# A change to a kernel

A Trainium2 kernel in Tile for eight cores. Each change is traced through the code before it is run; then its result is given, and at the end why.

## The inputs

From the reference program:

~~~python
D_MODEL = 1024
BATCH = 1
SEQ = 512
DEPTH = 2
N_EVEN = (DEPTH + 1) // 2
N_ODD = DEPTH // 2
A_HEADS = 8
A_HEAD_DIM = 64
IDX_HEADS = 4
IDX_DIM = 64
TOPK_MAX = 256
Q_BLOCK = 128
B_HEADS = 4
B_DK = 64
B_DV = 128
GLA_RANK = 16
GLA_TAU = 16.0
GLA_CHUNK = 64
C_WIDTH = D_MODEL
CONV_WIDTH = 31
REL_BUCKETS = 32
REL_MAX_EXACT = 16
REL_MAX_DIST = 128
EPS = 1e-6
A_W = A_HEADS * A_HEAD_DIM
B_KW = B_HEADS * B_DK
B_VW = B_HEADS * B_DV
EVEN_SPLIT = [A_W, A_W, A_W, A_W,
              IDX_HEADS * IDX_DIM, IDX_DIM, IDX_HEADS,
              B_KW, B_KW, B_VW, B_VW, GLA_RANK]
EVEN_COLS = int(sum(EVEN_SPLIT))
ODD_SPLIT = [C_WIDTH, C_WIDTH, C_WIDTH]
ODD_COLS = int(sum(ODD_SPLIT))
MIX_W = A_W + B_VW
kernel_name = "hybrid_dsa_gla_conformer_block"
_drawn_inputs = setup_float32
def setup_float32(seed: int = 0) -> dict:
    key = jax.random.key(0)
    ks = jax.random.split(key, 20)
    f32 = jnp.float32
    nrm = lambda k, shape, s: jax.random.normal(k, shape, f32) * s
    return {
        "x": nrm(ks[0], (BATCH, SEQ, D_MODEL), 1.0),
        "rel_bias": nrm(ks[1], (REL_BUCKETS, A_HEADS), 0.5),
        "norm_even": 1.0 + nrm(ks[2], (N_EVEN, D_MODEL), 0.02),
        "w_in_even": nrm(ks[3], (N_EVEN, D_MODEL, EVEN_COLS), D_MODEL ** -0.5),
        "w_gla_lr": nrm(ks[4], (N_EVEN, GLA_RANK, B_KW), GLA_RANK ** -0.5),
        "b_gla_lr": nrm(ks[5], (N_EVEN, B_KW), 0.1),
        "gla_norm": 1.0 + nrm(ks[6], (N_EVEN, B_DV), 0.02),
        "w_out_even": nrm(ks[7], (N_EVEN, MIX_W, D_MODEL), MIX_W ** -0.5),
        "norm_odd": 1.0 + nrm(ks[8], (N_ODD, D_MODEL), 0.02),
        "w_in_odd": nrm(ks[9], (N_ODD, D_MODEL, ODD_COLS), D_MODEL ** -0.5),
        "conv_w": nrm(ks[10], (N_ODD, CONV_WIDTH, C_WIDTH), CONV_WIDTH ** -0.5),
        "conv_b": nrm(ks[11], (N_ODD, C_WIDTH), 0.02),
        "conv_ln_g": 1.0 + nrm(ks[12], (N_ODD, C_WIDTH), 0.02),
        "conv_ln_b": nrm(ks[13], (N_ODD, C_WIDTH), 0.02),
        "w_out_odd": nrm(ks[14], (N_ODD, C_WIDTH, D_MODEL), C_WIDTH ** -0.5),
        "norm_f": 1.0 + nrm(ks[15], (D_MODEL,), 0.02),
    }
def setup_float32(seed=0):
    import zlib
    import numpy as np
    out = dict(_drawn_inputs(seed))
    spreads = {}
    factors = {'norm_even': 2.949,
     'b_gla_lr': 2.97,
     'gla_norm': 6.568,
     'norm_odd': 6.336,
     'conv_b': 4.409,
     'conv_ln_g': 7.643,
     'conv_ln_b': 8.0,
     'norm_f': 2.864}
    for name, (base, spread) in spreads.items():
        noise = np.random.default_rng([zlib.crc32(name.encode()), seed]).standard_normal(out[name].shape)
        drawn = base * np.exp(spread * noise) if base else spread * noise
        out[name] = __import__('jax').numpy.asarray(drawn.astype(out[name].dtype))
    for name, factor in factors.items():
        out[name] = (out[name] * factor).astype(out[name].dtype)
    return out
def setup_inputs():
    return {k: jnp.asarray(v).astype(jnp.bfloat16) for k, v in setup_float32(0).items()}
~~~

## The kernel

This version passes the check below.

~~~python
import math
from contextlib import ExitStack
import numpy as np
import ml_dtypes
from concourse import mybir
import concourse.bass as bass
from concourse.replica_groups import PhysicalAddress, get_dma_mask_from_physical, logical_to_physical_core_id
BF = mybir.dt.bfloat16
F32 = mybir.dt.float32
I16 = mybir.dt.int16
AF = mybir.ActivationFunctionType
OP = mybir.AluOpType
AX = mybir.AxisListType
ALL = ("core_a", "core_b", "hbm")
GRP = [list(range(8))]
EPS = 1e-6
NEG = -30000.0
def input_shard_spec():
    return {
        "x": (None, ALL, None),
        "conv_w": (None, None, ALL),
        "conv_b": (None, ALL),
    }
def _bucket(d):
    if d < 16:
        return d
    v = np.float32(np.log(np.float32(d) / np.float32(16))) / np.float32(math.log(8.0)) * np.float32(16)
    return min(16 + int(np.float32(v)), 31)
def _consts():
    cb = np.zeros((128, 343), np.float32)
    for j in range(2):
        cb[64 * j : 64 * j + 64, 0:64] = np.arange(64)[:, None] <= np.arange(64)[None, :]
    for hp in range(4):
        for j in range(2):
            for b in range(16):
                cb[32 * hp + 16 * j + b, 167 + 64 * j + 63 - b] = 1.0
    le = lambda t: -(np.arange(64)[:, None] <= np.asarray(t)[None, :]).astype(np.float32)
    t = np.arange(64)
    mid = np.array([15, 47])
    cb[:64, 64:128] = le(t) - le(mid[t // 32])
    cb[:64, 128:130] = le(mid)
    cb[:64, 130:132] = le([63, 63]) - le(mid)
    cb[:64, 132:134] = le([47, 47]) - le(mid)
    cb[:64, 134:135] = le([63])
    cb[:, 135:167] = np.tile(np.eye(32), (4, 1))
    oh = np.zeros((33, 1024), np.float32)
    for u in range(1024):
        d = 511 - u
        oh[32 if d < 0 else _bucket(d), u] = 1.0
    tab = np.zeros((8, 16), np.float32)
    for c in range(8):
        tab[c, :8] = np.arange(8) < c
        tab[c, 8] = 64 * c
        tab[c, 9] = 64 * c - 320
    b16 = lambda a: a.astype(ml_dtypes.bfloat16)
    return b16(cb), b16(oh), tab
def kernel(tc, ins, outs):
    nc = tc.nc
    V, S, G, T = nc.vector, nc.scalar, nc.gpsimd, nc.tensor
    out = outs[0]
    cb_np, oh_np, tab_np = _consts()
    cb_d = nc.inline_tensor(cb_np, name="kc_bf")
    oh_d = nc.inline_tensor(oh_np, name="kc_oh")
    tab_d = nc.inline_tensor(tab_np, name="kc_tab")
    rdram = nc.dram_tensor("relbias_tab", [8, 1024], BF)
    ET = mybir.EngineType
    def gated(inst, dep):
        tc.add_manual_dep(inst.ins, dep.name, mybir.DependencyInfo(mybir.DependencyClass.Sync, mybir.DependencyReason.DATA), reason="queue order")
    with tc.sbuf_pool(name="sb", bufs=1) as P, tc.sbuf_pool(name="sw", bufs=4) as PW, tc.psum_pool(name="psl", bufs=4) as PL, tc.psum_pool(
        name="psa", bufs=4
    ) as PA, tc.manual_schedule(engines={ET.PE, ET.SP, ET.Activation, ET.DVE, ET.Pool}), ExitStack() as es:
        TAGS = {"junk0": "jk", "junk1": "jk", "junk2": "jk"}
        for a, b in (
            ("xg", "thg"),
            ("xh", "tht"),
            ("rl0", "dc"),
            ("rl1", "dg_"),
            ("bias", "nn"),
            ("cp", "sc"),
            ("oh", "x1"),
            ("rsb", "pay"),
            ("xl", "hn1"),
            ("wgb", "vc"),
            ("az", "ln"),
            ("ez", "thl"),
            ("lz", "sl_"),
            ("nz", "xf"),
        ):
            TAGS[a] = TAGS[b] = "sh_" + a
        def st(shape, dt, name):
            if name in ("wk", "wv", "wq", "wqk", "wvb", "wga"):
                return PW.tile(shape, dt, name=name, tag="w8")
            return P.tile(shape, dt, name=name, tag=TAGS.get(name, name))
        def ps(shape, name, dt=F32):
            return PA.tile(shape, dt, name=name, tag="ps")
        def psl(shape, name, dt=F32):
            return PL.tile(shape, dt, name=name, tag="psl")
        kiA = st([64, 8, 64], F32, "kiA")
        kTA = st([128, 8, 256], BF, "kTA")
        vA = st([128, 4, 512], BF, "vA")
        kvA = st([128, 8, 260], BF, "kvA")
        h1x = [st([128, 8, 128], BF, f"h1{j}") for j in range(4)]
        rec = st([128, 8, 128], BF, "rec")
        y0 = st([128, 8, 256], BF, "y0")
        y1 = st([128, 8, 256], BF, "y1")
        for t in (y0, y1):
            G.memset(t[:], 0.0)
        RX = dict(kiA=kiA, kTA=kTA, vA=vA, kvA=kvA, rec=rec, y0=y0, y1=y1)
        RX.update({f"h1{j}": t for j, t in enumerate(h1x)})
        cc = es.enter_context(tc.collective(replica_groups=GRP, shared_outs=[t[:] for t in RX.values()], sems=len(RX)))
        SEM = dict(zip(RX, cc.sems))
        mhalf = st([128, 1], F32, "mhalf")
        V.memset(mhalf[:], -0.5)
        epsc = st([128, 1], F32, "epsc")
        V.memset(epsc[:], EPS)
        S.preload_act_table_set("natural_log_exp_and_others")
        x2 = st([128, 512], BF, "x2")
        nc.sync.dma_start(out=x2[0:64, :], in_=ins["x"][0, :, 0:512])
        S.dma_start(out=x2[64:128, :], in_=ins["x"][0, :, 512:1024])
        vecg = st([8, 128], BF, "vecg")
        S.dma_start(out=vecg[:], in_=ins["norm_even"][0].rearrange("(k p) -> k p", p=128))
        we = ins["w_in_even"][0].rearrange("(k p) n -> p k n", p=128)
        wkw = st([128, 8, 68], BF, "wkw")
        nc.sync.dma_start(out=wkw[:], in_=we[:, :, 2304:2372])
        wqi = st([128, 8, 256], BF, "wqi")
        nc.sync.dma_start(out=wqi[:], in_=we[:, :, 2048:2304])
        cb = st([128, 343], BF, "cb")
        S.dma_start(out=cb[:], in_=cb_d[:, :])
        wglr = st([17, 256], BF, "wglr")
        S.dma_start(out=wglr[0:16, :], in_=ins["w_gla_lr"][0])
        S.dma_start(out=wglr[16:17, :], in_=ins["b_gla_lr"][0:1, :])
        dif = st([128, 256], F32, "dif")
        G.iota(dif[:], [[1, 256]], base=0, channel_multiplier=-1, allow_small_or_imprecise_dtypes=True)
        tb = st([128, 256], F32, "tb")
        for u in range(2):
            sl = slice(64 * u, 64 * u + 64)
            G.iota(tb[sl, :], [[1, 256]], base=1 + 256 * u, channel_multiplier=0, allow_small_or_imprecise_dtypes=True)
        G.tensor_scalar(tb[:], tb[:], -(2.0 ** -110), None, OP.mult)
        idt = st([128, 128], BF, "idt")
        wz = st([128, 512], BF, "wz")
        V.memset(wz[:], 0.0)
        V.tensor_scalar(idt[:], dif[:, 0:128], 0.0, None, OP.is_equal)
        ident = idt[:]
        id32 = st([128, 128], F32, "id32")
        V.tensor_scalar(id32[:], dif[:, 0:128], 0.0, None, OP.is_equal)
        pairm = st([128, 2, 64], F32, "pairm")
        V.tensor_tensor(
            pairm[:], id32[:, 0:64].unsqueeze(1).to_broadcast([128, 2, 64]), id32[:, 64:128].unsqueeze(1).to_broadcast([128, 2, 64]), OP.add
        )
        ones32 = st([64, 128], F32, "ones32")
        V.memset(ones32[:], 1.0)
        def spin(n, name):
            p_ = ps([128, 512], "spin" + name)
            for i in range(n):
                T.matmul(p_[:], lhsT=wz[:, 0:128], rhs=wz[:], start=True, stop=True)
        spin(6, "0")
        pid = nc.sync.partition_id()
        tab = st([128, 16], F32, "tab")
        nc.sync.dma_start(out=tab[:], in_=tab_d[bass.ds(pid, 1), :].to_broadcast([128, 16]))
        relb = st([33, 8], BF, "relb")
        V.memset(relb[32:33, :], NEG)
        G.dma_start(out=relb[0:32, :], in_=ins["rel_bias"][:, :])
        oh = st([33, 1024], BF, "oh")
        G.dma_start(out=oh[:], in_=oh_d[:, :])
        i2 = st([128, 2, 2, 64], BF, "i2")
        i2l = i2[:, 0].rearrange("p a c -> p (a c)")
        i2u = i2[:, 1].rearrange("p a c -> p (a c)")
        tri = cb[:, 0:64]
        rev = cb[:, 167:343]
        cum = cb[0:64, 64:135]
        ones_k = st([128, 128], BF, "ones_k")
        V.memset(ones_k[:], 1.0 / 1024.0)
        def rms_scale(ss, name):
            pt = ps([128, 1], name + "_ps")
            T.matmul(pt[:], lhsT=pairm[:].rearrange("p a t -> p (a t)"), rhs=ss[:], start=True, stop=True)
            ms = st([128, 1], F32, name + "_ms")
            V.tensor_scalar(ms[:], pt[:], 1.0 / 1024.0, EPS, OP.mult, OP.add)
            r = st([128, 1], F32, name + "_r")
            G.tensor_tensor(r[:], ms[:], mhalf[:], OP.pow)
            return r
        def col_bcast(col, n, name):
            d = st([n, n], F32, name + "_d")
            V.tensor_scalar(d[:], id32[0:n, 0:n], col, None, OP.mult)
            pt = ps([128, n], name + "_p")
            T.matmul(pt[:], lhsT=ones32[0:n, :], rhs=d[:], start=True, stop=True)
            return pt
        def gcol(v, base):
            return v[:, base : base + 8].rearrange("p (nh j) -> p j nh", nh=2).unsqueeze(3).to_broadcast([128, 4, 2, 64])
        junk0 = st([128, 512], BF, "junk0")
        ss0 = st([128, 1], F32, "ss0")
        S.activation(junk0[:], x2[:], AF.Square, accum_out=ss0[:])
        pt0 = ps([128, 4, 128], "pt0", BF)
        for j in range(4):
            T.transpose(pt0[:, j, :], x2[:, 128 * j : 128 * j + 128], ident)
        spin(1, "z")
        pv = ps([128, 8], "pv", BF)
        T.transpose(pv[:], vecg[:], ident[0:8, 0:8])
        vg = st([128, 8], F32, "vg")
        V.tensor_copy(vg[:], pv[:])
        xg = st([128, 4, 2, 64], F32, "xg")
        V.tensor_tensor(xg[:], pt0[:].rearrange("p j (nh t) -> p j nh t", nh=2), gcol(vg, 0), OP.mult)
        r0 = rms_scale(ss0, "r0")
        spin(3, "a")
        xh = st([128, 4, 2, 64], BF, "xh")
        S.copy(xh[:], xg[:])
        xl = st([128, 4, 2, 64], BF, "xl")
        V.tensor_tensor(xl[:], xg[:], xh[:], OP.subtract)
        pr0 = col_bcast(r0[0:64, :], 64, "r0b")
        rbc = st([128, 64], F32, "rbc")
        S.copy(rbc[:], pr0[:])
        def hk(k):
            return hT[:, k % 4, k // 4, :]
        def proj_T(dst_ps, w, c0, m):
            for k in range(8):
                T.matmul(dst_ps, lhsT=w[:, k, c0 : c0 + m], rhs=hk(k), start=(k == 0), stop=(k == 7))
        def xparts():
            for a, xt in enumerate((xh, xl)):
                for k in range(8):
                    yield a * 8 + k, k, xt[:, k % 4, k // 4, :]
        pki = ps([64, 64], "pki")
        for i, k, xk in xparts():
            T.matmul(pki[:], lhsT=wkw[:, k, 0:64], rhs=xk, start=(i == 0), stop=(i == 15))
        kiT = st([64, 64], F32, "kiT")
        t_ki = V.tensor_tensor(kiT[:], pki[:], rbc[0:64, :], OP.mult).ins
        cc.remote_dma_broadcast_einops(kiA[:], kiT[:], remote_sem=SEM["kiA"], repeat="R p f -> S p R f")
        cc.wait_inc(SEM["kiA"], 16, acquire=[kiA[:]])
        hT = st([128, 4, 2, 64], BF, "hT")
        G.tensor_tensor(
            hT[:].rearrange("p j n t -> p (j n) t"), xg[:].rearrange("p j n t -> p (j n) t"), rbc[:].unsqueeze(1).to_broadcast([128, 8, 64]), OP.mult
        )
        cp = st([128, 256], F32, "cp")
        for u in range(2):
            sl = slice(64 * u, 64 * u + 64)
            V.tensor_scalar(cp[sl, :], dif[sl, :], tab[sl, 8 + u : 9 + u], -1.0e30, OP.is_gt, OP.mult)
        V.tensor_tensor(cp[:], cp[:], tb[:], OP.add)
        pqi = ps([64, 4, 64], "pqi")
        for h in range(4):
            for i, k, xk in xparts():
                T.matmul(pqi[:, h, :], lhsT=wqi[:, k, 64 * h : 64 * h + 64], rhs=xk, start=(i == 0), stop=(i == 15))
        qiT = st([64, 4, 64], F32, "qiT")
        S.copy(qiT[:], pqi[:])
        pw = ps([128, 4], "pw")
        for j in range(2):
            for i, k, xk in xparts():
                T.matmul(pw[64 * j : 64 * j + 64, :], lhsT=xk, rhs=wkw[:, k, 64:68], start=(i == 0), stop=(i == 15))
        wcol = st([128, 4], F32, "wcol")
        V.tensor_copy(wcol[:], pw[:])
        wd = st([128, 2, 64], F32, "wd")
        for pr in range(2):
            for j in range(2):
                sl = slice(64 * j, 64 * j + 64)
                V.tensor_scalar(wd[sl, pr, :], ident[sl, 64 * j : 64 * j + 64], wcol[sl, 2 * pr + j : 2 * pr + j + 1], None, OP.mult)
        def wload(name, c0, dep=None):
            w = st([128, 8, 512], BF, name)
            d = nc.sync.dma_start(out=w[:], in_=we[:, :, c0 : c0 + 512])
            if dep is not None:
                gated(d, dep)
            return w
        wgb = st([128, 8, 528], BF, "wgb")
        nc.sync.dma_start(out=wgb[:], in_=we[:, :, 3396:3924])
        wqk = st([128, 8, 512], BF, "wqk")
        nc.sync.dma_start(out=wqk[:, 0:1], in_=we[:, 0:1, 2372:2884])
        gated(nc.sync.dma_start(out=wqk[:, 1:8], in_=we[:, 1:8, 2372:2884]), t_ki)
        wvb = wload("wvb", 2884)
        wk = wload("wk", 512)
        kif = kiA[:].rearrange("p r t -> p (r t)")
        cum32 = st([64, 71], F32, "cum32")
        G.tensor_copy(cum32[:], cum)
        G.memset(i2[:], 0.0)
        for j in range(2):
            sl = slice(64 * j, 64 * j + 64)
            G.tensor_copy(i2[sl, j], ident[sl, sl].unsqueeze(1).to_broadcast([64, 2, 64]))
        lrT = st([17, 64], BF, "lrT")
        G.memset(lrT[:], 1.0)
        sf = [st([128, 2, 16], F32, f"sf{i}") for i in range(4)]
        for t in sf:
            G.memset(t[:], 0.0)
        plr = ps([16, 64], "plr")
        proj_T(plr[:], wgb, 512, 16)
        S.copy(lrT[0:16, :], plr[:])
        pz = ps([64, 256], "pz")
        rl, psc = [], []
        for pr in range(2):
            pc_ = ps([128, 512], f"psc{pr}")
            T.matmul(pc_[:], lhsT=qiT[:, 2 * pr : 2 * pr + 2, :].rearrange("p h t -> p (h t)"), rhs=kif, start=True, stop=True)
            r = st([128, 512], F32, f"rl{pr}")
            if pr == 0:
                S.activation(r[:], pc_[:], AF.Relu)
            else:
                V.tensor_scalar(r[:], pc_[:], 0.0, None, OP.max)
            rl.append(r)
        T.matmul(pz[:], lhsT=lrT[:], rhs=wglr[:], start=True, stop=True)
        pscore = ps([128, 256], "pscore")
        for pr in range(2):
            for u in range(2):
                T.matmul(
                    pscore[64 * u : 64 * u + 64, :],
                    lhsT=wd[:, pr, :],
                    rhs=rl[pr][:, 256 * u : 256 * u + 256],
                    start=(pr == 0),
                    stop=(pr == 1),
                    skip_group_check=True,
                )
            if pr == 0:
                T.matmul(pscore[:], lhsT=id32[:], rhs=cp[:], start=False, stop=False, skip_group_check=True)
        vec = st([57, 128], BF, "vec")
        G.dma_start(out=vec[0:8, :], in_=ins["norm_odd"][0].rearrange("(k p) -> k p", p=128))
        G.dma_start(out=vec[8:16, :], in_=ins["conv_ln_g"][0].rearrange("(k p) -> k p", p=128))
        G.dma_start(out=vec[16:24, :], in_=ins["conv_ln_b"][0].rearrange("(k p) -> k p", p=128))
        G.dma_start(out=vec[24:25, :], in_=ins["gla_norm"][0:1, :])
        G.dma_start(out=vec[25:26, :], in_=ins["conv_b"][0:1, :])
        G.dma_start(out=vec[26:57, :], in_=ins["conv_w"][0])
        az = st([64, 256], F32, "az")
        S.activation(az[:], pz[:], AF.Abs)
        ez = st([64, 256], F32, "ez")
        S.activation(ez[:], az[:], AF.Exp, scale=-1.0)
        nz = st([64, 256], F32, "nz")
        S.activation(nz[:], pz[:], AF.Relu, scale=-1.0)
        lz = st([64, 256], F32, "lz")
        S.activation(lz[:], ez[:], AF.Ln, bias=1.0)
        work = st([128, 256], F32, "work")
        sc = st([128, 256], F32, "sc")
        srt = st([128, 16, 8], F32, "srt")
        for b in range(16):
            srct = pscore if b == 0 else work
            V.max(srt[:, b, :], srct[:])
            if b < 15:
                V.match_replace(out=work[:], in_to_replace=srt[:, b, :], in_values=srct[:], imm_value=-3.0e38)
            if b == 0:
                S.copy(sc[:], pscore[:])
        srf = srt[:].rearrange("p b e -> p (b e)")
        swp = st([128, 128], F32, "swp")
        V.tensor_copy(swp[0:64, :], srf[64:128, ::-1])
        V.tensor_copy(swp[64:128, :], srf[0:64, ::-1])
        top = st([128, 128], F32, "top")
        V.tensor_tensor(top[:], srf, swp[:], OP.max)
        thr = st([128, 1], F32, "thr")
        V.tensor_reduce(thr[:], top[:], AX.X, OP.min)
        pen = st([128, 256], BF, "pen")
        V.tensor_scalar(pen[:], sc[:], thr[:], NEG, OP.is_lt, OP.mult)
        rsb = st([8, 1024], BF, "rsb")
        for n2 in range(2):
            pr8 = ps([8, 512], f"pr8{n2}")
            T.matmul(pr8[:], lhsT=relb[:], rhs=oh[:, 512 * n2 : 512 * n2 + 512], start=True, stop=True)
            S.copy(rsb[:, 512 * n2 : 512 * n2 + 512], pr8[:])
        wq = wload("wq", 0)
        nc.sync.dma_start(out=rdram[:, :], in_=rsb[:])
        wv = wload("wv", 1024)
        bias = st([128, 560], BF, "bias")
        nc.sync.dma_start(out=bias[:], in_=bass.AP(rdram, pid * (-64) + 448, [[1024, 8], [1, 16], [1, 560]]))
        pbc = ps([128, 2, 71], "pbc")
        for hp in range(2):
            for z, zt in enumerate((nz, lz)):
                T.matmul(pbc[:, hp, :], lhsT=zt[:, 128 * hp : 128 * hp + 128], rhs=cum32[:], start=(z == 0), stop=(z == 1))
        dm = st([128, 2, 64], F32, "dm")
        S.copy(dm[:], pbc[:, :, 0:64])
        dmk = st([128, 2, 64], F32, "dmk")
        G.tensor_scalar(dmk[:], dm[:], -640.0, None, OP.max)
        dmq = st([128, 2, 64], F32, "dmq")
        fex = st([128, 3, 2, 2], F32, "fex")
        S.activation(fex[:].rearrange("p i a s -> p a i s"), pbc[:, :, 64:70].rearrange("p a (i s) -> p a i s", i=3), AF.Exp, scale=1.0 / 16)
        bl = st([128, 2], F32, "bl")
        S.copy(bl[:], pbc[:, :, 70])
        pqk = ps([128, 4, 64], "pqk")
        for i in (2, 3, 0, 1):
            proj_T(pqk[:, i, :], wqk, 128 * i, 128)
        qkb = st([128, 4, 64], F32, "qkb")
        S.copy(qkb[:, 2:4], pqk[:, 2:4])
        e2 = st([128, 2, 2, 32], F32, "e2")
        fl = lambda t: t[:].rearrange("p a s t -> p (a s t)")
        S.activation(fl(e2), dmk[:].rearrange("p a t -> p (a t)"), AF.Exp, scale=-1.0 / 16)
        S.mul(qkb[:, 0:2], pqk[:, 0:2], 0.125)
        pvb = ps([128, 512], "pvb")
        for k in range(8):
            for j in range(2):
                T.matmul(pvb[64 * j : 64 * j + 64, :], lhsT=hk(k), rhs=wvb[:, k, :], start=(k == 0), stop=(k == 7))
        vb = st([128, 512], BF, "vb")
        S.copy(vb[:], pvb[:])
        q1 = st([128, 2, 2, 32], BF, "q1")
        k1 = st([128, 2, 2, 32], BF, "k1")
        G.tensor_tensor(fl(k1), qkb[:, 2:4].rearrange("p a t -> p (a t)"), fl(e2), OP.mult)
        q2 = st([128, 2, 2, 32], BF, "q2")
        k2 = st([128, 2, 2, 32], BF, "k2")
        kB = st([128, 2, 2, 32], BF, "kB")
        def fbc(i):
            return fex[:, i].unsqueeze(3).to_broadcast([128, 2, 2, 32])
        G.tensor_tensor(k2[:], k1[:], fbc(1), OP.mult)
        pgb = ps([128, 256], "pgb")
        for k in range(8):
            for hp in range(2):
                T.matmul(pgb[64 * hp : 64 * hp + 64, :], lhsT=hk(k), rhs=wgb[:, k, 256 * hp : 256 * hp + 256], start=(k == 0), stop=(k == 7))
        pkt = ps([64, 2, 128], "pkt", BF)
        for hp in range(2):
            T.transpose(pkt[:, hp, :], k2[:, hp].rearrange("p s t -> p (s t)"), ident)
        kk = st([64, 2, 128], BF, "kk")
        S.copy(kk[:], pkt[:])
        pkv = ps([128, 2, 128], "pkv")
        for hp in range(2):
            for j in range(2):
                h = 2 * hp + j
                T.matmul(pkv[64 * j : 64 * j + 64, hp, :], lhsT=kk[:, hp, 64 * j : 64 * j + 64], rhs=vb[0:64, 128 * h : 128 * h + 128], start=True, stop=True)
        kvs = st([128, 260], BF, "kvs")
        G.tensor_copy(kvs[:, 256:258], bl[:])
        G.tensor_tensor(kvs[:, 258:260], bl[:], kvs[:, 256:258], OP.subtract)
        G.tensor_scalar(dmq[:], dm[:], 640.0, None, OP.min)
        t_kv = S.copy(kvs[:, 0:256], pkv[:].rearrange("p a e -> p (a e)")).ins
        cc.remote_dma_broadcast_einops(kvA[:], kvs[:], remote_sem=SEM["kvA"], repeat="R p f -> S p R f")
        cc.wait_inc(SEM["kvA"], 16, acquire=[kvA[:]])
        e1 = st([128, 2, 2, 32], F32, "e1")
        S.activation(fl(e1), dmq[:].rearrange("p a t -> p (a t)"), AF.Exp, scale=1.0 / 16)
        S.preload_act_table_set("exp_and_others")
        pk = ps([128, 4, 64], "pk")
        for hp in range(4):
            proj_T(pk[:, hp, :], wk, 128 * hp, 128)
        kT = st([128, 4, 64], BF, "kT")
        t_k = S.copy(kT[:], pk[:]).ins
        cc.remote_dma_broadcast_einops(kTA[:], kT[:].rearrange("p h t -> p (h t)"), remote_sem=SEM["kTA"], repeat="R p f -> S p R f")
        cc.wait_inc(SEM["kTA"], 16, acquire=[kTA[:]])
        pvt = ps([128, 57], "pvt", BF)
        T.transpose(pvt[:], vec[:], ident[0:57, 0:57])
        vt = st([128, 57], F32, "vt")
        S.copy(vt[:], pvt[:])
        gn2 = st([128, 1], F32, "gn2")
        G.tensor_scalar(gn2[:], vt[:, 24:25], 0.5, None, OP.mult)
        wga = wload("wga", 1536, t_k)
        woe = st([128, 8, 1024], BF, "woe")
        def load_woe(kq):
            return nc.sync.dma_start(
                out=woe[:, 2 * kq : 2 * kq + 2], in_=ins["w_out_even"][0, 256 * kq : 256 * kq + 256].rearrange("(k p) n -> p k n", p=128)
            )
        load_woe(2)
        load_woe(3)
        G.tensor_tensor(fl(q1), qkb[:, 0:2].rearrange("p a t -> p (a t)"), fl(e1), OP.mult)
        G.tensor_tensor(kB[:], k1[:], fbc(2), OP.mult)
        G.tensor_tensor(q2[:], q1[:], fbc(0), OP.mult)
        thb = st([128, 256], F32, "thb")
        S.activation(thb[:], pgb[:], AF.Tanh, scale=0.5)
        gbs = st([128, 256], F32, "gbs")
        S.copy(gbs[:], pgb[:])
        gb1 = st([128, 256], F32, "gb1")
        S.activation(gb1[:], thb[:], AF.Identity, bias=1.0)
        spin(2, "k")
        pq = ps([128, 4, 64], "pq")
        for hp in range(4):
            proj_T(pq[:, hp, :], wq, 128 * hp, 128)
        qT = st([128, 4, 64], BF, "qT")
        S.mul(qT[:], pq[:], 0.125)
        lg = [psl([128, 512], f"lg{hp}") for hp in range(4)]
        for a in range(4):
            for hp in range(4):
                sl = slice(32 * hp, 32 * hp + 32)
                T.matmul(
                    lg[hp][:], lhsT=rev[sl, 16 * a : 16 * a + 128], rhs=bias[sl, 16 * a : 16 * a + 512], start=(a == 0), stop=False, skip_group_check=True
                )
        pat = ps([128, 2, 64], "pat")
        for hp in range(2):
            for j in range(2):
                sl = slice(64 * j, 64 * j + 64)
                T.matmul(pat[sl, hp, 0:32], lhsT=k1[sl, hp].rearrange("p s t -> p (s t)"), rhs=q1[sl, hp, 0, :], start=True, stop=True)
                T.matmul(pat[sl, hp, 32:64], lhsT=kB[sl, hp].rearrange("p s t -> p (s t)"), rhs=q1[sl, hp, 1, :], start=True, stop=True)
        at = st([128, 2, 64], BF, "at")
        at0 = st([128, 2, 64], BF, "at0")
        S.copy(at0[:], pat[:])
        G.tensor_tensor(at[:], at0[:], tri.unsqueeze(1).to_broadcast([128, 2, 64]), OP.mult)
        mskb = tab[:, 0:8].unsqueeze(1).to_broadcast([128, 2, 8])
        bla = st([128, 2, 8], F32, "bla")
        kvt = kvA[:, :, 256:260].rearrange("p m (i a) -> p i a m", i=2)
        G.tensor_tensor(bla[:], kvt[:, 0], kvt[:, 1], OP.add)
        G.tensor_tensor(sf[0][:, :, 0:7], bla[:, :, 1:8], mskb[:, :, 1:8], OP.mult)
        for i, d in enumerate((1, 2, 4)):
            G.tensor_tensor(sf[i + 1][:, :, 0:8], sf[i][:, :, 0:8], sf[i][:, :, d : d + 8], OP.add)
        wex = st([128, 2, 8], F32, "wex")
        S.activation(wex[:], sf[3][:, :, 0:8], AF.Exp, scale=1.0 / 16)
        wm = st([128, 8, 2], F32, "wm")
        G.tensor_tensor(wm[:].rearrange("p m a -> p a m"), wex[:], mskb, OP.mult)
        qw = st([128, 8, 2, 64], BF, "qw")
        G.tensor_tensor(
            qw[:],
            q2[:].rearrange("p a s t -> p a (s t)").unsqueeze(1).to_broadcast([128, 8, 2, 64]),
            wm[:].unsqueeze(3).to_broadcast([128, 8, 2, 64]),
            OP.mult,
        )
        wc2 = st([128, 31], F32, "wc2")
        dgw = st([128, 31, 32], BF, "dgw")
        upad = st([128, 30 + 512], BF, "upad")
        gb2 = st([128, 256], F32, "gb2")
        G.tensor_tensor(gb2[:], gb1[:], gbs[:], OP.mult)
        for hp in range(4):
            for j in range(2):
                sl = slice(64 * j, 64 * j + 64)
                T.matmul(
                    lg[hp][sl, :],
                    lhsT=qT[sl, hp, :],
                    rhs=kTA[sl, :, 64 * hp : 64 * hp + 64],
                    start=False,
                    stop=False,
                    skip_group_check=True,
                )
        for hp in range(4):
            T.matmul(lg[hp][:, 0:256], lhsT=i2l, rhs=pen[:], start=False, stop=False, skip_group_check=True)
            T.matmul(lg[hp][:, 256:512], lhsT=i2u, rhs=pen[:], start=False, stop=True, skip_group_check=True)
        sm = st([128, 4], F32, "sm")
        p, mxs = [], []
        for hp in range(4):
            mx = st([128, 1], F32, f"mx{hp}")
            V.tensor_reduce(mx[:], lg[hp][:], AX.X, OP.max, negate=True)
            mxs.append(mx)
            p.append(st([128, 4, 8, 16], BF, f"p{hp}"))
        def att_exp(hp):
            S.activation(p[hp][:], lg[hp][:].rearrange("p (r q s) -> p q r s", r=8, q=4), AF.Exp, bias=mxs[hp][:], accum_out=sm[:, hp : hp + 1])
        att_exp(0)
        att_exp(1)
        pvv = ps([128, 256], "pvv")
        for k in range(8):
            for nh in range(2):
                T.matmul(pvv[64 * nh : 64 * nh + 64, :], lhsT=hk(k), rhs=wv[:, k, 256 * nh : 256 * nh + 256], start=(k == 0), stop=(k == 7))
        vo = st([64, 512], BF, "vo")
        S.copy(vo[:, 0:256], pvv[0:64, :])
        t_v = S.copy(vo[:, 256:512], pvv[64:128, :]).ins
        cc.remote_dma_broadcast_einops(vA[:], vo[:], remote_sem=SEM["vA"], repeat="R (q p) f -> S (R p) q f", sizes={"q": 4, "p": 16})
        cc.wait_inc(SEM["vA"], 16, acquire=[vA[:]])
        pobs = [ps([128, 128], f"pob{j}") for j in range(2)]
        for m in range(-1, 8):
            for h in range(4):
                hp, j = h // 2, h % 2
                sl = slice(64 * j, 64 * j + 64)
                po_ = pobs[j][64 * hp : 64 * hp + 64, :]
                if m < 0:
                    T.matmul(po_, lhsT=at[sl, hp, :], rhs=vb[sl, 128 * h : 128 * h + 128], start=True, stop=False)
                else:
                    T.matmul(po_, lhsT=qw[sl, m, hp, :], rhs=kvA[sl, m, 128 * hp : 128 * hp + 128], start=False, stop=(m == 7))
        sso = st([128, 2], F32, "sso")
        jo = st([128, 128], BF, "jo")
        for j in range(2):
            S.activation(jo[:], pobs[j][:], AF.Square, accum_out=sso[:, j : j + 1])
        mso = st([128, 2], F32, "mso")
        G.tensor_scalar(mso[:], sso[:], 1.0 / 128.0, EPS, OP.mult, OP.add)
        rso = st([128, 2], F32, "rso")
        G.tensor_tensor(rso[:], mso[:], mhalf[:].to_broadcast([128, 2]), OP.pow)
        mix = st([128, 8, 64], BF, "mix")
        att_exp(2)
        att_exp(3)
        obn = st([128, 256], BF, "obn")
        for j in range(2):
            S.mul(obn[:, 128 * j : 128 * j + 128], pobs[j][:], rso[:, j : j + 1])
        ob = st([128, 256], BF, "ob")
        G.tensor_tensor(ob[:], gb2[:], obn[:], OP.mult)
        G.memset(upad[:, 0:30], 0.0)
        G.tensor_scalar(wc2[:], vt[:, 26:57], 0.5, None, OP.mult)
        G.tensor_tensor(
            dgw[:], cb[:, 135:167].unsqueeze(1).to_broadcast([128, 31, 32]), wc2[:].unsqueeze(2).to_broadcast([128, 31, 32]), OP.mult
        )
        for kq in (0, 1):
            gated(load_woe(kq), t_v)
        wodd = st([128, 3, 8, 128], BF, "wodd")
        wo_src = ins["w_in_odd"][0].rearrange("(k p) n -> p k n", p=128)
        for g3 in range(3):
            nc.sync.dma_start(out=wodd[:, g3], in_=wo_src[:, :, bass.ds(pid * 128 + g3 * 1024, 128)])
        nf = st([128, 512], BF, "nf")
        for nh in range(2):
            nc.sync.dma_start(
                out=nf[64 * nh : 64 * nh + 64, :],
                in_=ins["norm_f"][nh * 512 : nh * 512 + 512].unsqueeze(0).to_broadcast([64, 512]),
            )
        pga = ps([128, 4, 64], "pga")
        for hp in range(4):
            proj_T(pga[:, hp, :], wga, 128 * hp, 128)
        tha = st([128, 4, 64], F32, "tha")
        S.activation(tha[:], pga[:], AF.Tanh, scale=0.5)
        pT = st([128, 4, 4, 128], BF, "pT")
        poa = ps([128, 4, 64], "poa")
        ptp, drs = [], []
        for hp in range(4):
            rs = st([128, 1], F32, f"rs{hp}")
            V.reciprocal(rs[:], sm[:, hp : hp + 1])
            dr = st([128, 128], BF, f"dr{hp}")
            V.tensor_scalar(dr[:], ident, rs[:], None, OP.mult)
            drs.append(dr)
        spin(3, "m")
        for hp in range(4):
            pt_ = psl([128, 4, 128], f"ptp{hp}")
            for q in range(4):
                T.matmul(pt_[:, q, :], lhsT=p[hp][:, q].rearrange("p r s -> p (r s)"), rhs=drs[hp][:], start=True, stop=True)
            (S.copy if hp % 2 else V.tensor_copy)(pT[:, hp], pt_[:])
        pmb = ps([128, 2, 128], "pmb", BF)
        for j in range(2):
            T.transpose(pmb[:, j, :], ob[:, 128 * j : 128 * j + 128], ident)
        S.mul(mix[:, 4:8, :].rearrange("p (a j) t -> p j a t", a=2), pmb[:].rearrange("p j (a t) -> p j a t", a=2), gn2[:])
        sga = st([128, 4, 64], F32, "sga")
        V.scalar_tensor_tensor(
            sga[:].rearrange("p h t -> p (h t)"), tha[:].rearrange("p h t -> p (h t)"), 1.0, pga[:].rearrange("p h t -> p (h t)"), OP.add, OP.mult
        )
        px1 = ps([128, 512], "px1")
        def out0(ks):
            for k in ks:
                for nh in range(2):
                    T.matmul(
                        px1[64 * nh : 64 * nh + 64, :], lhsT=mix[:, k, :], rhs=woe[:, k, 512 * nh : 512 * nh + 512], start=(k == 4), stop=(k == 3)
                    )
        for hp in range(4):
            for j in range(2):
                h = 2 * hp + j
                for q in range(4):
                    T.matmul(
                        poa[64 * j : 64 * j + 64, hp, :],
                        lhsT=vA[:, q, 64 * h : 64 * h + 64],
                        rhs=pT[:, hp, q, 64 * j : 64 * j + 64],
                        start=(q == 0),
                        stop=(q == 3),
                    )
        V.scalar_tensor_tensor(mix[:, 0:4, :], poa[:], 0.5, sga[:], OP.mult, OP.mult)
        out0(range(4, 8))
        out0(range(0, 4))
        S.preload_act_table_set("natural_log_exp_and_others")
        def rms_ln(ss, name):
            pt = ps([128, 1], name + "_ps")
            for a in range(2):
                T.matmul(pt[:], lhsT=pairm[:].rearrange("p a t -> p (a t)"), rhs=ss[:, a : a + 1], start=(a == 0), stop=(a == 1))
            l = st([128, 1], F32, name + "_l")
            S.activation(l[:], pt[:], AF.Ln, scale=1.0 / 1024.0, bias=epsc[:])
            r = st([128, 1], F32, name + "_r")
            S.activation(r[:], l[:], AF.Exp, scale=-0.5)
            return r
        x1 = st([128, 512], F32, "x1")
        ss1 = st([128, 2], F32, "ss1")
        junk1 = st([128, 512], BF, "junk1")
        hs = [slice(0, 256), slice(256, 512)]
        for a in range(2):
            V.tensor_tensor(x1[:, hs[a]], px1[:, hs[a]], x2[:, hs[a]], OP.add)
            S.activation(junk1[:, hs[a]], x1[:, hs[a]], AF.Square, accum_out=ss1[:, a : a + 1])
        hn1 = st([128, 512], BF, "hn1")
        V.tensor_copy(hn1[:], x1[:])
        r1 = rms_ln(ss1, "r1")
        S.preload_act_table_set("exp_and_others")
        dr1 = st([128, 128], BF, "dr1")
        V.tensor_scalar(dr1[:], ident, r1[:], None, OP.mult)
        pt1 = ps([128, 4, 128], "pt1")
        h1 = st([128, 4, 2, 64], BF, "h1")
        for j in range(4):
            T.matmul(pt1[:, j, :], lhsT=hn1[:, 128 * j : 128 * j + 128], rhs=dr1[:], start=True, stop=True)
        for j in range(4):
            t_h1 = V.tensor_tensor(
                h1[:, j],
                pt1[:, j].rearrange("p (nh t) -> p nh t", nh=2),
                vt[:, 0:8].rearrange("p (nh j) -> p j nh", nh=2)[:, j].unsqueeze(2).to_broadcast([128, 2, 64]),
                OP.mult,
            ).ins
            cc.remote_dma_broadcast_einops(
                h1x[j][:], h1[:, j].rearrange("p n t -> p (n t)"), remote_sem=SEM[f"h1{j}"], repeat="R p f -> S p R f"
            )
        for j in range(4):
            cc.wait_inc(SEM[f"h1{j}"], 16, acquire=[h1x[j][:]])
        woo = st([128, 8, 1024], BF, "woo")
        d = nc.sync.dma_start(out=woo[:], in_=ins["w_out_odd"][0].rearrange("(k p) n -> p k n", p=128))
        gated(d, t_h1)
        spin(8, "2")
        pp = [psl([128, 512], f"pp{g3}") for g3 in range(3)]
        for ja in ((0,), (1,), (2, 3)):
            for g3 in (1, 0, 2):
                for j in ja:
                    for nh in range(2):
                        T.matmul(
                            pp[g3][:],
                            lhsT=wodd[:, g3, 4 * nh + j, :],
                            rhs=h1x[j][:, :, 64 * nh : 64 * nh + 64],
                            start=(j == 0 and nh == 0),
                            stop=(j == 3 and nh == 1),
                        )
        thg = st([128, 512], F32, "thg")
        tht = st([128, 512], F32, "tht")
        pay = st([128, 8, 2, 64], BF, "pay")
        for a in range(2):
            S.activation(thg[:, hs[a]], pp[1][:, hs[a]], AF.Tanh, scale=0.5)
            V.scalar_tensor_tensor(upad[:, 30 + 256 * a : 286 + 256 * a], thg[:, hs[a]], 1.0, pp[0][:, hs[a]], OP.add, OP.mult)
        S.activation(tht[:], pp[2][:], AF.Tanh, scale=0.5)
        pc = [ps([128, 512], f"pc{g}") for g in range(4)]
        vc = st([128, 4, 512], BF, "vc")
        for i in range(31):
            for g in range(4):
                j = i % 4
                T.matmul(
                    pc[g][32 * j : 32 * j + 32, :],
                    lhsT=dgw[32 * g : 32 * g + 32, i, :],
                    rhs=upad[32 * g : 32 * g + 32, i : i + 512],
                    start=(i < 4),
                    stop=(i + 4 > 30),
                    skip_group_check=True,
                )
        V.scalar_tensor_tensor(
            pay[:, :, 1, :], tht[:].rearrange("p (r t) -> p r t", r=8), 1.0, pp[2][:].rearrange("p (r t) -> p r t", r=8), OP.add, OP.mult
        )
        py = [psl([128, 256], f"py{a}") for a in range(2)]
        for a in range(2):
            for g in range(4):
                (V.tensor_copy if g % 2 else S.copy)(vc[:, g, hs[a]], pc[g][:, hs[a]])
            for g in range(4):
                T.matmul(py[a][32 * g : 32 * g + 32, :], lhsT=cb[:, 135:167], rhs=vc[:, g, hs[a]], start=True, stop=True, skip_group_check=True)
        S.activation(pay[:, 0:4, 0, :], py[0][:].rearrange("p (r t) -> p r t", r=4), AF.Identity, bias=vt[:, 25:26])
        V.tensor_scalar(pay[:, 4:8, 0, :], py[1][:].rearrange("p (r t) -> p r t", r=4), vt[:, 25:26], None, OP.add)
        S.preload_act_table_set("natural_log_exp_and_others")
        cc.remote_dma_broadcast_einops(rec[:], pay[:].rearrange("p r a t -> p r (a t)"), remote_sem=SEM["rec"], rearrange="R p S f -> S p R f")
        cc.wait_inc(SEM["rec"], 16, acquire=[rec[:]])
        spin(9, "3")
        pmu = ps([128, 64], "pmu")
        for k in range(8):
            T.matmul(pmu[:], lhsT=ones_k[:], rhs=rec[:, k, 0:64], start=(k == 0), stop=(k == 7))
        spin(4, "4")
        ks = [slice(0, 4), slice(4, 8)]
        def bch(t):
            return t.unsqueeze(1).to_broadcast([128, 4, 64])
        def bcc(c0, a):
            return vt[:, c0 + 4 * a : c0 + 4 * a + 4].unsqueeze(2).to_broadcast([128, 4, 64])
        dc = st([128, 8, 64], F32, "dc")
        dsq = st([128, 8, 64], BF, "dsq")
        pva = ps([128, 64], "pva")
        for a in range(2):
            V.tensor_tensor(dc[:, ks[a]], rec[:, ks[a], 0:64], bch(pmu[:]), OP.subtract)
            S.activation(dsq[:, ks[a]], dc[:, ks[a]], AF.Square)
        for k in range(8):
            T.matmul(pva[:], lhsT=ones_k[:], rhs=dsq[:, k, :], start=(k == 0), stop=(k == 7))
        lv = st([128, 64], F32, "lv")
        S.activation(lv[:], pva[:], AF.Ln, bias=epsc[:])
        rv = st([128, 64], F32, "rv")
        S.activation(rv[:], lv[:], AF.Exp, scale=-0.5)
        S.preload_act_table_set("exp_and_others")
        spin(7, "5")
        dg_ = st([128, 8, 64], F32, "dg_")
        nn = st([128, 8, 64], F32, "nn")
        ln = st([128, 8, 64], F32, "ln")
        thl = st([128, 8, 64], F32, "thl")
        sl_ = st([128, 8, 64], F32, "sl_")
        f = st([128, 8, 64], BF, "f")
        for a in range(2):
            V.tensor_tensor(dg_[:, ks[a]], dc[:, ks[a]], bcc(8, a), OP.mult)
        pcs = [slice(0, 2), slice(2, 5), slice(5, 8)]
        def pb(t, kk):
            return t.unsqueeze(1).to_broadcast([128, kk.stop - kk.start, 64])
        def ln_piece(kk):
            V.tensor_tensor(nn[:, kk], dg_[:, kk], pb(rv[:], kk), OP.mult)
            V.tensor_tensor(ln[:, kk], nn[:, kk], vt[:, 16 + kk.start : 16 + kk.stop].unsqueeze(2).to_broadcast([128, kk.stop - kk.start, 64]), OP.add)
            S.activation(thl[:, kk], ln[:, kk], AF.Tanh, scale=0.5)
            G.tensor_tensor(sl_[:, kk], ln[:, kk], rec[:, kk, 64:128], OP.mult)
        def f_piece(kk):
            V.scalar_tensor_tensor(f[:, kk], thl[:, kk], 1.0, sl_[:, kk], OP.add, OP.mult)
        ln_piece(pcs[0])
        ln_piece(pcs[1])
        f_piece(pcs[0])
        ln_piece(pcs[2])
        f_piece(pcs[1])
        f_piece(pcs[2])
        S.preload_act_table_set("natural_log_exp_and_others")
        px2 = ps([128, 512], "px2")
        for k in range(8):
            for nh in range(2):
                T.matmul(px2[64 * nh : 64 * nh + 64, :], lhsT=f[:, k, :], rhs=woo[:, k, 512 * nh : 512 * nh + 512], start=(k == 0), stop=(k == 7))
        xf = st([128, 512], F32, "xf")
        ss2 = st([128, 2], F32, "ss2")
        junk2 = st([128, 512], BF, "junk2")
        for a in range(2):
            V.scalar_tensor_tensor(xf[:, hs[a]], px2[:, hs[a]], 0.25, x1[:, hs[a]], OP.mult, OP.add)
            S.activation(junk2[:, hs[a]], xf[:, hs[a]], AF.Square, accum_out=ss2[:, a : a + 1])
        r2 = rms_ln(ss2, "r2")
        yo = st([128, 512], BF, "yo")
        for a in range(2):
            V.scalar_tensor_tensor(yo[:, hs[a]], xf[:, hs[a]], r2[:], nf[:, hs[a]], OP.mult, OP.mult)
        for arm in tc.SwitchCoreId([ET.Pool], n=512):
            rank = arm.logical % 8
            node = arm.pa.node_id
            phys = [logical_to_physical_core_id(arm.logical - rank + r, node, trn_type="TRN2") for r in range(8)]
            masks = [get_dma_mask_from_physical(p_, phys[0]) for p_ in phys]
            to = PhysicalAddress.from_phys(phys[0])
            for a, yr in enumerate((y0, y1)):
                cc.remote_dma(
                    yr[:, rank, :], yo[:, hs[a]], remote_sem=SEM[f"y{a}"], pid=to.pnc, routing_id=to.rid, dma_engine_mask=masks[rank]
                )
            if rank == 0:
                for a, yr in enumerate((y0, y1)):
                    cc.wait_inc(SEM[f"y{a}"], sum(m.bit_count() for m in masks), acquire=[yr[:]])
        ov = out[0].rearrange("(r t) (n a c) -> n a t r c", r=8, n=2, a=2)
        for a, yr in enumerate((y0, y1)):
            for nh in range(2):
                (nc.sync if nh == 0 else S).dma_start(out=ov[nh, a], in_=yr[64 * nh : 64 * nh + 64])
~~~

## The check

Each version is built for the chip and then run in the instruction-level simulator with its race detector on. The run must end, and the outputs must be finite and agree with the reference within bounds. A version can fail by a data race, a semaphore race, a deadlock, NaN or inf, wrong values, a read of memory that it has not written, or a refusal by the build. The simulator fills memory that was never written with NaN and refuses most reads of bytes that still belong to an earlier tile. Tile gives a tile its slot at its first write; tiles of one tag take their slots in the order in which the code first writes them, while other ready work may be reordered; a deadlock over slots is found when the kernel is built.

## Change 1, to the kernel above

~~~diff
--- before.py
+++ after.py
@@ -103,7 +103,7 @@
         rec = st([128, 8, 128], BF, "rec")
         y0 = st([128, 8, 256], BF, "y0")
         y1 = st([128, 8, 256], BF, "y1")
-        for t in (y0, y1):
+        for t in ():
             G.memset(t[:], 0.0)
         RX = dict(kiA=kiA, kTA=kTA, vA=vA, kvA=kvA, rec=rec, y0=y0, y1=y1)
         RX.update({f"h1{j}": t for j, t in enumerate(h1x)})
~~~

### Trace

1. One hunk: `for t in (y0, y1):` becomes `for t in ():`, so `G.memset(t[:], 0.0)` is never issued. Touched: y0 and y1, each [128, 8, 256] BF, 4096 bytes per partition, in pool `sb` under their own tags. No semaphore, PSUM bank, shape or index changes. `RX` still holds both tiles, and the number of `cc.sems` stays 11.

2. Do y0 and y1 still get a slot? Both still enter `shared_outs=[t[:] for t in RX.values()]`. kiA, kTA, vA, kvA, rec and the four h1 tiles enter the same list with no engine write ahead of it, and their bytes come only from broadcasts. Listing a tile there therefore suffices to place it. Two tags with bufs=1 and no other user cannot form a cycle over slots. The space total is unchanged.

3. Does the removed memset carry an order that something else needs? It was the first Pool work and was traced before `cc` was entered. The next `G` call is `G.iota(dif[:], ...)`, which touches dif alone. Only accesses to y0 and y1 need the memset's order. With it gone, one writer is left, the remote DMA at the end, so the hunk creates no new pair of unordered writes. This closes at the absence of any other local writer of yr.

4. Who writes y0 and y1 now? The only line is `cc.remote_dma(yr[:, rank, :], yo[:, hs[a]], ..., pid=to.pnc, routing_id=to.rid, ...)`, with `to = PhysicalAddress.from_phys(phys[0])`. The loop by hand:
   - rank 0 sends yo[:, 0:256] to y0[:, 0, :] on core 0 and yo[:, 256:512] to y1[:, 0, :] on core 0.
   - rank 3 sends to y0[:, 3, :] and y1[:, 3, :], again on core 0.
   - rank 7 sends to y0[:, 7, :] and y1[:, 7, :] on core 0.

   Every destination is core 0's SBUF. The eight slices of 256 columns cover all 2048 columns and 128 partitions there.

5. Does core 0 read only written bytes? `if rank == 0:` waits on SEM["y0"] and SEM["y1"] for `sum(m.bit_count() for m in masks)`, acquiring `yr[:]`. The sum is over all eight senders' masks, so every slice has arrived. The Trainium skill's DMA page says that only the full count of a completion semaphore means all data has landed, and this wait asks for the total. Core 0's data is complete, and its result does not depend on the zeros.

6. What of cores 1 to 7? The output loop stands after the switch and outside any test of rank: `(nc.sync if nh == 0 else S).dma_start(out=ov[nh, a], in_=yr[64 * nh : 64 * nh + 64])`. Every core issues four of these. On rank 3, for a = 0, nh = 0, the source is y0[0:64], all 8 × 256 columns. Which write put bytes there on rank 3? Its own remote_dma writes core 0's y0. No peer targets rank 3. The arm has no `wait_inc`, and no engine writes y0 locally. Previously the memset supplied zeros; now nothing does.

7. Could earlier contents make those bytes valid? y0's tag is not in the `TAGS` sharing list, and the tile lives from the start of the kernel in a pool with bufs=1, so no earlier tile leaves data. The simulator's fill for never-written memory is NaN, and the DMA on cores 1 to 7 reads 4096 bytes per partition of it for each tile.

8. Could the read be harmless because only core 0's output counts? With the memset, cores 1 to 7 wrote zeros into their `out` and the version passed, so their values seem not to decide the comparison. The check, however, also names a read of memory the run has not written, and finite outputs. Both conditions concern the read and its NaN whichever core's values are compared. The printed lines do not show how the outputs of cores 1 to 7 are used, which leaves a small chance of a pass.

9. Remaining place: `out` rows. ov covers the full output on each core, as before, with the same queues. No new overlap arises.

10. Weighing: the only fault is the output DMA on cores 1 to 7 reading y0 and y1 with no writer on those cores, certain on every schedule. It is met at the read itself, before any output comparison. NaN in those cores' outputs is the same fault seen later, so it ranks second. Forecast: failure by a read of never-written memory.

Verdict before the run: it reads memory that it has not written, or goes out of bounds (chance of passing: 10 in 100).

### Result

The version read memory that it had not written, or went out of bounds.

~~~text
concourse.bass_interp.WorkerFailure: Worker process crashed during simulation: 2 (exit code 1), 3 (exit code 1), 4 (exit code 1), 5 (exit code 1), 6 (exit code 1), 7 (exit code 1), 8 (exit code 1)
Worker 2 raised RuntimeError: Attempt to read data for sbuf tensor y0_117 (id: 15) accessed memory that's uninitialized
(The other workers' errors are in this exception's `raised`, and on stderr.)
~~~

## Trying a fix

Step 6 found this: y0_117 is y0, read by the unguarded output DMA. Seven workers, 2 to 8, crashed, matching the seven ranks without a writer; their numbering likely starts at 1. A repair can give those ranks another written source, and wz's existing zeros serve without restoring the fill.

~~~diff
--- before.py
+++ after.py
@@ -764,4 +764,5 @@
         for a in range(2):
             V.scalar_tensor_tensor(yo[:, hs[a]], xf[:, hs[a]], r2[:], nf[:, hs[a]], OP.mult, OP.mult)
+        ov = out[0].rearrange("(r t) (n a c) -> n a t r c", r=8, n=2, a=2)
         for arm in tc.SwitchCoreId([ET.Pool], n=512):
             rank = arm.logical % 8
@@ -777,6 +778,7 @@
                 for a, yr in enumerate((y0, y1)):
                     cc.wait_inc(SEM[f"y{a}"], sum(m.bit_count() for m in masks), acquire=[yr[:]])
-        ov = out[0].rearrange("(r t) (n a c) -> n a t r c", r=8, n=2, a=2)
-        for a, yr in enumerate((y0, y1)):
-            for nh in range(2):
-                (nc.sync if nh == 0 else S).dma_start(out=ov[nh, a], in_=yr[64 * nh : 64 * nh + 64])
+            for a, yr in enumerate((y0, y1)):
+                for nh in range(2):
+                    sl = slice(64 * nh, 64 * nh + 64)
+                    src = yr[sl] if rank == 0 else wz[sl, 0:256].unsqueeze(1).to_broadcast([64, 8, 256])
+                    G.dma_start(out=ov[nh, a], in_=src)
~~~

Rank 0 still reads y0 and y1 behind its full counts. Every other rank writes the same zeros from wz, which is memset early and never rewritten, so no rank reads an unwritten byte and every output row stays covered. The space total is unchanged. The new risk is the build: four Pool DMAs now stand in each arm, and the join must account for their completion. The number of DMAs per arm is equal, which favours a pass. Chance of passing: 72 in 100.

The patched version passed the check.

The run confirms that the check passes once ranks 1 to 7 stop reading y0 and y1; the patched version was not run on a chip. The patch cures the fault: rank 0 reads both tiles inside its arm, behind that arm's counts, and the others store wz's zeros. It gives up issuing the output DMAs from SP and Activation. Filling y0 and y1 only in the other ranks' arms is another place, untested.

## Why change 1 failed

The rule is that a `dma_start` that reads an SBUF tile needs bytes written on that core; it comes from the check and the message. The count declared under `if rank == 0:` gives the other ranks no bytes. Before the change, `G.memset(t[:], 0.0)` protected these reads.

On a chip (not run) rank 0's data is complete, and the others would store leftover SBUF bytes. Zeros there passed, though the use of those outputs is not printed.

The trace in hindsight. Step 6 decided it, and its finding holds. Step 5 is false in "`if rank == 0:` waits on SEM["y0"] and SEM["y1"]": `cc.wait_inc` as called here executes nothing and declares the count; core 0's output DMA, which reads the acquired buffers, does the waiting. Its finding about core 0 stands. Step 8's doubt rested on how the outputs of cores 1 to 7 are used, which is not printed; the result settles that the read itself is refused. The patched version leaves that use open, since it stores zeros there as the kernel before the change did. Step 10's later NaN was not run.

To carry over. When a local fill of a buffer is removed and a remote send fills that buffer on one rank only, check every rank that still reads it for a writer of its own copy; a count declared or padded for it delivers no bytes.
